# A change to a kernel

A Trainium2 kernel in Tile for eight cores. Each change is traced through the code before it is run; then its result is given, and at the end why.

## The inputs

From the reference program:

~~~python
D_MODEL = 1024
BATCH = 1
SEQ = 1024
DEPTH = 1
CHUNK = 64
D_MIX = D_MODEL
D_CONV = D_MIX // 2
CONV_GROUPS = 8
CONV_WIDTH = 31
HEAD_DIM = 64
N_HEADS = (D_MIX - D_CONV) // HEAD_DIM
N_KV = 2
GROUP = N_HEADS // N_KV
WINDOW = 128
WINDOW_CHUNKS = WINDOW // CHUNK
IN_COLS = 2 * D_CONV + N_HEADS * HEAD_DIM + 2 * N_KV * HEAD_DIM
N_EXPERTS = 32
TOP_K = 4
D_FF = D_MODEL
SWIGLU_LIMIT = 7.0
SWIGLU_ALPHA = 1.702
EXPERT_BLOCK = 128
EPS = 1e-5
kernel_name = "hybrid_conformer_swa_sink_moe_block"
_drawn_inputs = setup_float32
def setup_float32(seed: int = 0) -> dict:
    key = jax.random.key(0)
    ks = jax.random.split(key, 20)
    f32 = jnp.float32
    nrm = lambda k, shape, s: jax.random.normal(k, shape, f32) * s
    return {
        "x": nrm(ks[0], (BATCH, SEQ, D_MODEL), 1.0),
        "norm1_g": 1.0 + nrm(ks[1], (D_MODEL,), 0.02),
        "w_in": nrm(ks[2], (D_MODEL, IN_COLS), D_MODEL ** -0.5),
        "conv_w": nrm(ks[3], (CONV_WIDTH, D_CONV), CONV_WIDTH ** -0.5),
        "conv_b": nrm(ks[4], (D_CONV,), 0.02),
        "conv_ln_g": 1.0 + nrm(ks[5], (D_CONV,), 0.02),
        "conv_ln_b": nrm(ks[6], (D_CONV,), 0.02),
        "q_norm_g": 1.0 + nrm(ks[7], (HEAD_DIM,), 0.02),
        "k_norm_g": 1.0 + nrm(ks[8], (HEAD_DIM,), 0.02),
        "sinks": nrm(ks[9], (N_HEADS,), 1.0),
        "w_out": nrm(ks[10], (D_MIX, D_MODEL), D_MIX ** -0.5),
        "norm2_g": 1.0 + nrm(ks[11], (D_MODEL,), 0.02),
        "router_w": nrm(ks[12], (D_MODEL, N_EXPERTS), D_MODEL ** -0.5),
        "router_b": nrm(ks[13], (N_EXPERTS,), 0.01),
        "w1": nrm(ks[14], (N_EXPERTS, D_MODEL, 2 * D_FF), D_MODEL ** -0.5),
        "b1": nrm(ks[15], (N_EXPERTS, 2 * D_FF), 0.02),
        "w2": nrm(ks[16], (N_EXPERTS, D_FF, D_MODEL), D_FF ** -0.5),
        "b2": nrm(ks[17], (N_EXPERTS, D_MODEL), 0.02),
    }
def setup_float32(seed=0):
    import zlib
    import numpy as np
    out = dict(_drawn_inputs(seed))
    spreads = {}
    factors = {'q_norm_g': 6.055, 'k_norm_g': 3.577, 'sinks': 4.121, 'b1': 5.498, 'b2': 6.289}
    for name, (base, spread) in spreads.items():
        noise = np.random.default_rng([zlib.crc32(name.encode()), seed]).standard_normal(out[name].shape)
        drawn = base * np.exp(spread * noise) if base else spread * noise
        out[name] = __import__('jax').numpy.asarray(drawn.astype(out[name].dtype))
    for name, factor in factors.items():
        out[name] = (out[name] * factor).astype(out[name].dtype)
    return out
def setup_inputs():
    return {k: jnp.asarray(v).astype(jnp.bfloat16) for k, v in setup_float32(0).items()}
~~~

## The kernel

This version passes the check below. Parts that the changes do not touch are left out, as marked.

~~~python
import numpy as np
import ml_dtypes
import concourse.bass as bass
from concourse import mybir
from concourse.libnrt import PhysicalAddress, get_dma_mask_from_physical
from concourse.replica_groups import logical_to_physical_core_id
BF = mybir.dt.bfloat16
F32 = mybir.dt.float32
U32 = mybir.dt.uint32
I32 = mybir.dt.int32
ET = mybir.EngineType
AF = mybir.ActivationFunctionType
OP = mybir.AluOpType
AX = mybir.AxisListType
GROUPS = [list(range(8))]
EPS = 1e-5
W = 32
NE = 4
def input_shard_spec():
    return {}
def kernel(tc, ins, outs):
    nc = tc.nc
    out = outs[0]
    PS = bass.MemoryType.PSUM
    V, S, P, T, G = nc.vector, nc.scalar, nc.sync, nc.tensor, nc.gpsimd
# ... lines 26 to 37 left out
    pid = nc.sync.partition_id()
    pidg = nc.gpsimd.partition_id()
    from contextlib import ExitStack
    with ExitStack() as es:
        big = es.enter_context(tc.tile_pool(name="big", bufs=1))
        wk = es.enter_context(tc.tile_pool(name="wk", bufs=1))
        pa = es.enter_context(tc.tile_pool(name="pa", bufs=5, space=PS))
        pcp = es.enter_context(tc.tile_pool(name="pcp", bufs=1, space=PS))
        pt = es.enter_context(tc.tile_pool(name="pt", bufs=2, space=PS))
        def bank():
            return pa.tile([128, 512], F32, name="bank")
        def tbank():
            return pt.tile([128, 1024], BF, name="tbank")
        es.enter_context(tc.manual_schedule(engines={ET.PE, ET.Activation, ET.DVE, ET.SP}))
        front = es.enter_context(ExitStack())
        front.enter_context(tc.manual_schedule(engines={ET.Pool}))
# ... lines 54 to 56 left out
        F = 2 * K48
        D = 3 * K48
        M = 3 * K48 + 32768
        r0 = [R0]
        def early(shape, dtype, name):
            n = int(np.prod(shape[1:])) * (4 if dtype in (F32, U32, I32) else 2)
            t = big.tile(shape, dtype, name=name, offset=r0[0])
            r0[0] += (n + 31) // 32 * 32
            assert r0[0] <= R0 + 8192
            return t
        xb = big.tile([128, 1024], BF, name="xb", offset=M)
        xa = big.tile([128, 1024], BF, name="xa", offset=F + 30720)
        w_qkv = [big.tile([128, 2, 768], BF, name=f"w_qkv{i}", offset=F + 3072 * i) for i in range(4)]
        w_cv = [big.tile([128, 4, 1024], BF, name=f"w_cv{i}", offset=F + 12288 + 8192 * i) for i in range(2)]
        w_o = [big.tile([128, 4, 1024], BF, name=f"w_o{i}", offset=F + 32768 + 8192 * i) for i in range(2)]
        win = ins["w_in"].rearrange("(k p) f -> p k f", p=128)
        wout = ins["w_out"].rearrange("(k p) f -> p k f", p=128)
        cb = wk.tile([128, 512], BF, name="cb")
        ident, tri, iota, ones = cb[:, 0:128], cb[:, 128:256], cb[:, 256:288], cb[:, 384:512]
# ... lines 76 to 78 left out
        S.dma_start(out=cb[:], in_=c_bf[:])
        S.dma_start(out=w_qkv[0][:], in_=win[:, 0:2, 1024:1792])
        S.dma_start(out=rowsA[0:8, :], in_=ins["norm1_g"][:].rearrange("(r c) -> r c", c=128))
        S.dma_start(out=rowsB[:], in_=ins["conv_w"][:, :].flatten().rearrange("(r c) -> r c", c=128))
# ... lines 83 to 86 left out
        flag = wk.tile([64, 1], F32, name="flag")
# ... lines 88 to 94 left out
        G.dma_start(out=rowsA[8:16, :], in_=ins["norm2_g"][:].rearrange("(r c) -> r c", c=128))
        G.dma_start(out=rowsA[16:80, :], in_=ins["b1"][bass.ds(pidg * 4, 4), :].rearrange("e (r c) -> (e r) c", c=128))
        G.dma_start(out=rowsA[80:81, 0:64], in_=ins["q_norm_g"][:].rearrange("(r c) -> r c", r=1))
        G.dma_start(out=rowsA[81:82, 0:64], in_=ins["k_norm_g"][:].rearrange("(r c) -> r c", r=1))
# ... lines 99 to 104 left out
        G.dma_start(out=cvb[:], in_=ins["conv_b"][:].rearrange("(r c) -> r c", r=1))
        lngb = big.tile([128, 2, 512], BF, name="lngb", offset=M + 14336)
        G.dma_start(out=lngb[:, 0, :], in_=ins["conv_ln_g"][:].rearrange("(r c) -> r c", r=1).partition_broadcast(128))
        G.dma_start(out=lngb[:, 1, :], in_=ins["conv_ln_b"][:].rearrange("(r c) -> r c", r=1).partition_broadcast(128))
        rwt = early([128, 8, 32], BF, "rwt")
        G.dma_start(out=rwt[:], in_=ins["router_w"].rearrange("(k p) f -> p k f", p=128))
        rbt = early([128, 32], BF, "rbt")
        G.dma_start(out=rbt[:], in_=ins["router_b"][:].rearrange("(r c) -> r c", r=1).partition_broadcast(128))
        b2t = big.tile([32, 1024], BF, name="b2t", offset=M + 16384)
        G.dma_start(out=b2t[:], in_=ins["b2"][:, :])
# ... lines 115 to 117 left out
        for e in range(NE):
            base = (e % 3) * K48
            w1t.append([big.tile([128, 2048], BF, name=f"w1_{e}_{k}", offset=base + 4096 * k) for k in range(8)])
            w2t.append([big.tile([128, 2, 1024], BF, name=f"w2_{e}_{k}", offset=base + 32768 + 4096 * k) for k in range(4)])
        gate = [None]
        def gated(load):
            if gate[0] is not None:
                tc.add_manual_dep(load.ins, gate[0].ins.name,
                                  mybir.DependencyInfo(mybir.DependencyClass.Sync, mybir.DependencyReason.DATA),
                                  reason="the exchange goes before the later experts' weights")
        def load_w1(e, ks=range(8)):
            src1 = ins["w1"][bass.ds(pid * 4 + e, 1)].rearrange("o (k p) f -> p (o k) f", p=128)
            for k in ks:
                gated(P.dma_start(out=w1t[e][k][:], in_=src1[:, k, :]))
        def load_w2(e):
            src2 = ins["w2"][bass.ds(pid * 4 + e, 1)].rearrange("o (k p) f -> p (o k) f", p=128)
            for k in range(4):
                gated(P.dma_start(out=w2t[e][k][:], in_=src2[:, 2 * k:2 * k + 2, :]))
        g2b = big.tile([128, 1024], BF, name="g2b", offset=M + 12288)
# ... lines 137 to 140 left out
        nhalf = wk.tile([128, 16], F32, name="nhalf")
        V.memset(nhalf[:], -0.5)
        onesf = big.tile([128, 128], F32, name="onesf", offset=D + 32256)
# ... lines 144 to 146 left out
        oi = wk.tile([1, 9, 4], I32, name="oi")
        V.memset(oi[:], 0)
        xls, xgs, sgs = [], [], []
        for lst, nme in ((xls, "xl"), (xgs, "xg"), (sgs, "sg")):
            for i in range(3 if nme == "xl" else 2):
                t = wk.tile([128, 256], BF, name=f"{nme}{i}")
                V.memset(t[:], 0.0)
                lst.append(t)
        yc = wk.tile([128, 2, 4, 256], BF, name="yc")
        V.memset(yc[:], 0.0)
        vA = wk.tile([128, 82], F32, name="vA")
        vB = early([128, 124], BF, "vB")
        g1m = wk.tile([128, 8], F32, name="g1m")
        uh = big.tile([128, 8, 192], BF, name="uh", offset=R1)
        ul = big.tile([128, 8, 192], BF, name="ul", offset=R1 + 3072)
        uc = big.tile([128, 8, 160], BF, name="uc", offset=R1 + 6144)
        junk = big.tile([128, 1024], BF, name="junk", offset=F + 28672)
# ... lines 164 to 174 left out
        tg = pcp.tile([128, 512], F32, name="pc")
        T.matmul(tg[:, 0:8], lhsT=rowsA[0:8, :], rhs=ident[0:8, 0:8], start=True, stop=True)
        V.tensor_scalar(out=g1m[:], in0=tg[:, 0:8], scalar1=-1.0, scalar2=None, op0=OP.add)
# ... lines 178 to 182 left out
        S.activation(out=uh[:, :, 0:64], in_=t3, func=AF.Copy)
        g1b = g1m[:].unsqueeze(2)
        V.tensor_tensor(out=ul[:, 0:4, 64:192], in0=uh[:, 0:4, 64:192], in1=g1b[:, 0:4].to_broadcast([128, 4, 128]), op=OP.mult)
        V.tensor_tensor(out=ul[:, 4:8, 64:192], in0=uh[:, 4:8, 64:192], in1=g1b[:, 4:8].to_broadcast([128, 4, 128]), op=OP.mult)
        V.tensor_tensor(out=ul[:, :, 0:64], in0=uh[:, :, 0:64], in1=g1b.to_broadcast([128, 8, 64]), op=OP.mult)
        V.tensor_copy(vB[:], tb1[:, 512:636])
        V.tensor_tensor(out=uc[:], in0=uh[:, :, 32:192], in1=ul[:, :, 32:192], op=OP.add)
        e2 = wk.tile([128, 2], F32, name="e2")
        ms = wk.tile([128, 2], F32, name="ms")
        rab = wk.tile([128, 2], F32, name="rab")
        for i, src in ((1, xb), (0, xa)):
            S.activation(out=junk[:], in_=src[:], func=AF.Square, accum_out=ms[:, i:i + 1])
        V.tensor_scalar(out=ms[:], in0=ms[:], scalar1=1.0 / 1024, scalar2=EPS, op0=OP.mult, op1=OP.add)
        V.tensor_scalar(out=e2[:], in0=ms[:], scalar1=64 * EPS, scalar2=None, op0=OP.mult)
        G.tensor_tensor(out=rab[:], in0=ms[:], in1=nhalf[:, 0:2], op=OP.pow)
        ra, rb = rab[:, 0:1], rab[:, 1:2]
        diag = big.tile([128, 4, 31, 128], BF, name="diag", offset=D)
# ... lines 200 to 202 left out
        onS = [(1, 16), (1, 20)]
        def taps(eng, ct, t0):
            tn = min(4, 31 - t0)
            if eng is S:
                for t in range(t0, t0 + tn):
                    S.activation(out=diag[:, ct, t, :], in_=ident, func=AF.Copy, scale=vBf[:, t * 4 + ct:t * 4 + ct + 1])
                return
            eng.tensor_tensor(out=diag[:, ct, t0:t0 + tn, :], in0=ident.unsqueeze(1).to_broadcast([128, tn, 128]),
                              in1=vB3[:, ct, t0:t0 + tn].unsqueeze(2).to_broadcast([128, tn, 128]), op=OP.mult)
        dgb = big.tile([128, 128], F32, name="dgb", offset=D + 31744)
# ... lines 213 to 219 left out
        V.tensor_scalar(out=dgb[:], in0=identf[:], scalar1=rb, scalar2=0.5, op0=OP.mult, op1=OP.mult)
        V.tensor_scalar(out=dga[:], in0=identf[0:64, 0:64], scalar1=ra[0:64, :], scalar2=0.5, op0=OP.mult, op1=OP.mult)
        V.tensor_scalar(out=dga[:], in0=dga[:], scalar1=flag[:], scalar2=None, op0=OP.mult)
# ... lines 223 to 243 left out
        gqk = wk.tile([64, 1], F32, name="gqk")
        V.tensor_scalar(out=gqk[:], in0=vA[0:64, 80:81], scalar1=vA[0:64, 81:82], scalar2=8.0, op0=OP.mult, op1=OP.mult)
        sinkf = early([128, 4], F32, "sinkf")
        V.tensor_copy(sinkf[:], sinkr[:])
        b1l = wk.tile([128, 64], F32, name="b1l")
        V.tensor_scalar(out=b1l[:], in0=vA[:, 16:80], scalar1=1.0, scalar2=None, op0=OP.add)
        pb = pcp.tile([128, 512], F32, name="pc")
# ... lines 251 to 253 left out
        S.activation(out=rbh[:], in_=pb[:, 0:160], func=AF.Copy)
        ssq = wk.tile([128, 12], F32, name="ssq")
        sq = big.tile([128, 512], F32, name="sq", offset=M + 10240)
        sq2 = big.tile([128, 256], F32, name="sq2", offset=R1 + 15104)
        rq = wk.tile([128, 12], F32, name="rq")
        qn = big.tile([128, 8, 64], F32, name="qn", offset=R1 + 9984)
        kn = big.tile([128, 2, 2, 64], F32, name="kn", offset=R1 + 12032)
        S.activation(out=sq2[:, 0:128], in_=pskA[:, 0:128], func=AF.Square)
        S.activation(out=sq2[:, 128:256], in_=pskB[:, 0:128], func=AF.Square)
        V.tensor_reduce(out=ssq[:, 8:12], in_=sq2[:].rearrange("p (h d) -> p h d", d=64), axis=AX.X, op=OP.add)
        k3 = ssq[:, 8:12].rearrange("p (i g) -> p i g", i=2)
        V.tensor_tensor(out=k3, in0=k3, in1=e2[:].unsqueeze(2).to_broadcast([128, 2, 2]), op=OP.add)
        G.tensor_tensor(out=rq[:, 8:12], in0=ssq[:, 8:12], in1=nhalf[:, 0:4], op=OP.pow)
        S.activation(out=sq[:], in_=psq[:, 0:512], func=AF.Square)
        V.tensor_reduce(out=ssq[:, 0:8], in_=sq[:].rearrange("p (h d) -> p h d", d=64), axis=AX.X, op=OP.add)
        V.tensor_scalar(out=ssq[:, 0:8], in0=ssq[:, 0:8], scalar1=e2[:, 1:2], scalar2=None, op0=OP.add)
        G.tensor_tensor(out=rq[:, 0:8], in0=ssq[:, 0:8], in1=nhalf[:, 0:8], op=OP.pow)
# ... lines 271 to 281 left out
        z = big.tile([128, 4, 160], BF, name="z", offset=R1 + 8704)
        kT = big.tile([64, 2, 2, 128], F32, name="kT", offset=R1 + 4096)
        qT = big.tile([64, 2, 8, 64], F32, name="qT", offset=R1)
        rb2 = rbh[:].unsqueeze(1).to_broadcast([128, 2, 160])
        gss = [big.tile([128, 2, 160], F32, name=f"gs{cp}", offset=F + 9216 + 1280 * cp) for cp in range(2)]
        def conv_in(cp):
            pv, pg = bank(), bank()
            for part, ps in ((1, pg), (0, pv)):
                for c2 in range(2):
                    col = part * 512 + (cp * 2 + c2) * 128
                    for k in range(8):
                        T.matmul(ps[:, c2 * 160:(c2 + 1) * 160], lhsT=w_cv[k // 4][:, k % 4, col:col + 128], rhs=uc[:, k, :],
                                 start=(k == 0), stop=(k == 7))
            return pv, pg
        def gate_a(cp, pg):
            V.tensor_tensor(out=gss[cp][:], in0=pg[:, 0:320].rearrange("p (c t) -> p c t", c=2), in1=rb2, op=OP.mult)
            S.activation(out=gss[cp][:], in_=gss[cp][:], func=AF.Tanh)
        def gate_b(cp, pv):
            V.scalar_tensor_tensor(out=gss[cp][:], in0=gss[cp][:], scalar=1.0, in1=rb2, op0=OP.add, op1=OP.mult)
            V.tensor_tensor(out=z[:, cp * 2:cp * 2 + 2, :], in0=gss[cp][:], in1=pv[:, 0:320].rearrange("p (c t) -> p c t", c=2), op=OP.mult)
        pv0, pg0 = conv_in(0)
        gate_a(0, pg0)
        V.tensor_tensor(out=qn[:], in0=psq[:, 0:512].rearrange("p (h d) -> p h d", d=64),
                        in1=rq[:, 0:8].unsqueeze(2).to_broadcast([128, 8, 64]), op=OP.mult)
# ... lines 306 to 310 left out
        S.activation(out=kT[:].rearrange("p a g c -> p (a g c)"), in_=tk[0:64, 0:512], func=AF.Copy, scale=gqk[:])
        for hh in range(2):
# ... lines 313 to 323 left out
        mx = wk.tile([128, 2, 4], F32, name="mx")
        nmx = wk.tile([128, 2, 4], F32, name="nmx")
        den = wk.tile([128, 2, 4], F32, name="den")
        esk = wk.tile([128, 2, 4], F32, name="esk")
        ex = big.tile([128, 2, 4, 128], BF, name="ex", offset=R1 + 13056)
        pn = big.tile([128, 2, 4, 128], BF, name="pn", offset=R1 + 6144)
        pT = big.tile([128, 2, 4, 128], BF, name="pT", offset=R1 + 9984)
        mixT = big.tile([128, 8, 128], BF, name="mixT", offset=M + 2048)
# ... lines 332 to 338 left out
        for c in range(2):
            sc = scs[c]
            V.tensor_reduce(out=mx[:, c, :], in_=sc[:].rearrange("p (h c) -> p h c", h=4), axis=AX.X, op=OP.max)
            V.tensor_tensor(out=mx[:, c, :], in0=mx[:, c, :], in1=sinkf[:], op=OP.max)
            V.tensor_scalar(out=nmx[:, c, :], in0=mx[:, c, :], scalar1=-1.0, scalar2=None, op0=OP.mult)
            for hp in range(4):
                S.activation(out=ex[:, c, hp, :], in_=sc[:, hp * 128:(hp + 1) * 128], func=AF.Exp,
# ... lines 346 to 348 left out
        rwf = early([128, 8, 32], F32, "rwf")
        V.tensor_tensor(out=rwf[:], in0=rwt[:], in1=g2T.unsqueeze(2).to_broadcast([128, 8, 32]), op=OP.mult)
        for c in range(2):
            V.tensor_tensor(out=den[:, c, :], in0=den[:, c, :], in1=esk[:, c, :], op=OP.add)
            V.reciprocal(out=den[:, c, :], in_=den[:, c, :])
            V.tensor_tensor(out=pn[:, c], in0=ex[:, c], in1=den[:, c, :].unsqueeze(2).to_broadcast([128, 4, 128]), op=OP.mult)
        st = wk.tile([128, 4, 6], F32, name="st")
        mv = wk.tile([128, 2], F32, name="mv")
        rl = wk.tile([128, 1], F32, name="rl")
        pc = pcp.tile([128, 512], F32, name="pc")
        def conv(ct):
            acc = pc[:, ct * 128:(ct + 1) * 128] if ct < 3 else pc3[:, 0:128]
            T.matmul(acc, lhsT=ones[0:1, :], rhs=cvb[:, ct * 128:(ct + 1) * 128], start=True, stop=False)
            for tap in range(31):
                T.matmul(acc, lhsT=z[:, ct, 2 + tap:130 + tap], rhs=diag[:, ct, tap, :],
                         start=False, stop=(tap == 30))
        pc3 = bank()
        for ct in range(3):
            conv(ct)
        for c in range(2):
            tb = tbank()
            for hp in range(4):
                T.transpose(tb[:, hp * 128:(hp + 1) * 128], pn[:, c, hp, :], ident)
            S.activation(out=pT[:, c].rearrange("p a b -> p (a b)"), in_=tb[:, 0:512], func=AF.Copy)
        for ct in range(3):
            V.bn_stats(out=st[:, ct, :], in_=pc[:, ct * 128:(ct + 1) * 128])
        conv(3)
        V.bn_stats(out=st[:, 3, :], in_=pc3[:, 0:128])
        V.bn_aggr(out=mv[:], in_=st[:])
        V.tensor_scalar(out=rl[:], in0=mv[:, 1:2], scalar1=EPS, scalar2=None, op0=OP.add)
        G.tensor_tensor(out=rl[:], in0=rl[:], in1=nhalf[:, 0:1], op=OP.pow)
        ovs = []
        for c in range(2):
            ov = bank()
            ovs.append(ov)
            for hp in range(4):
                T.matmul(ov[:, hp * 128:(hp + 1) * 128], lhsT=vv[c][:, hp // 2, :, :], rhs=pT[:, c, hp, :], start=True, stop=True)
            for h2 in range(2):
                S.activation(out=mixT[h2 * 64:(h2 + 1) * 64, 4:8, c * 64:(c + 1) * 64],
                             in_=ov[h2 * 64:(h2 + 1) * 64, :].rearrange("p (h a t) -> p h a t", h=4, a=2)[:, :, h2, :], func=AF.Copy)
        ph = [bank(), bank()]
        for n in range(2):
            T.matmul(ph[n][:], lhsT=ident, rhs=xb[:, n * 512:(n + 1) * 512], start=True, stop=False)
        for k in range(4, 8):
            for n in range(2):
                T.matmul(ph[n][:], lhsT=mixT[:, k, :], rhs=w_o[k // 4][:, k % 4, n * 512:(n + 1) * 512], start=False, stop=False)
        y1 = big.tile([128, 512], F32, name="y1", offset=F)
        th = big.tile([128, 512], F32, name="th", offset=F + 2048)
        zs = big.tile([128, 512], BF, name="zs", offset=F + 4096)
        hv = [(slice(0, 384), pc[:, 0:384]), (slice(384, 512), pc3[:, 0:128])]
        for v_, src in hv:
            V.scalar_tensor_tensor(out=y1[:, v_], in0=src, scalar=mv[:, 0:1], in1=lngb[:, 0, v_], op0=OP.subtract, op1=OP.mult)
        hv = [slice(0, 256), slice(256, 512)]
        for v_ in hv:
            V.scalar_tensor_tensor(out=y1[:, v_], in0=y1[:, v_], scalar=rl[:], in1=lngb[:, 1, v_], op0=OP.mult, op1=OP.add)
            S.activation(out=th[:, v_], in_=y1[:, v_], func=AF.Tanh, scale=0.5)
        for i, v_ in enumerate(hv):
            V.scalar_tensor_tensor(out=zs[:, v_], in0=th[:, v_], scalar=1.0, in1=y1[:, v_], op0=OP.add, op1=OP.mult)
            tbz = tbank()
            for c2 in range(2):
                ct = 2 * i + c2
                T.transpose(tbz[:, c2 * 128:(c2 + 1) * 128], zs[:, ct * 128:(ct + 1) * 128], ident)
            S.activation(out=mixT[:, 2 * i:2 * i + 2, :].rearrange("p a b -> p (a b)"), in_=tbz[:, 0:256], func=AF.Copy, scale=0.5)
        for k in range(4):
            for n in range(2):
                T.matmul(ph[n][:], lhsT=mixT[:, k, :], rhs=w_o[0][:, k, n * 512:(n + 1) * 512], start=False, stop=(k == 3))
        h = big.tile([128, 1024], F32, name="h", offset=M + 4096)
        hT = big.tile([128, 8, 128], F32, name="hT", offset=F + 5120)
        vn = big.tile([128, 1024], BF, name="vn", offset=M + 8192)
        vcols = [slice(0, 512), slice(512, 768), slice(768, 1024)]
        vall = [big.tile([128, 8, v_.stop - v_.start], BF, name=f"vall{v_.start}", offset=D + 16 * v_.start) for v_ in vcols]
        msg = wk.tile([128, 32], BF, name="msg")
        msga = wk.tile([128, 8, 4], BF, name="msga")
        gb = es.enter_context(ExitStack())
        cc = gb.enter_context(tc.collective(replica_groups=GROUPS, shared_outs=[t[:] for t in vall] + [msga[:]], sems=4))
        to_wait = []
        def to_all(i, dst, src, **how):
            how = how or dict(repeat="R p f -> S p R f")
            to_wait.append((cc.sems[i], cc.remote_dma_broadcast_einops(dst, src, remote_sem=cc.sems[i], **how), dst))
        ss2 = wk.tile([128, 2], F32, name="ss2")
        r2 = wk.tile([128, 1], F32, name="r2")
# ... lines 430 to 433 left out
        V.tensor_tensor(out=r2[:], in0=ss2[:, 0:1], in1=ss2[:, 1:2], op=OP.add)
        V.tensor_scalar(out=r2[:], in0=r2[:], scalar1=1.0 / 1024, scalar2=EPS, op0=OP.mult, op1=OP.add)
        G.tensor_tensor(out=r2[:], in0=r2[:], in1=nhalf[:, 0:1], op=OP.pow)
        for n in range(2):
            ps = bank()
            for k in range(4):
                T.transpose(ps[:, k * 128:(k + 1) * 128], h[:, (n * 4 + k) * 128:(n * 4 + k + 1) * 128], identf[:])
            dst = hT[:, n * 4:(n + 1) * 4, :].rearrange("p a b -> p (a b)")
            if n == 0:
                V.tensor_copy(dst, ps[:])
            else:
                S.activation(out=dst, in_=ps[:], func=AF.Copy)
            v_ = slice(n * 512, (n + 1) * 512)
            V.scalar_tensor_tensor(out=vn[:, v_], in0=h[:, v_], scalar=r2[:], in1=g2b[:, v_], op0=OP.mult, op1=OP.mult)
        for i in range(2):
            to_all(i, vall[i][:], vn[:, vcols[i]])
        pl = bank()
        for k in range(8):
            T.matmul(pl[:, 0:32], lhsT=hT[:, k, :], rhs=rwf[:, k, :], start=(k == 0), stop=(k == 7))
        lg = early([128, 32], F32, "lg")
        V.scalar_tensor_tensor(out=lg[:], in0=pl[:, 0:32], scalar=r2[:], in1=rbt[:], op0=OP.mult, op1=OP.add)
        m8 = early([128, 8], F32, "m8")
        V.max(out=m8[:], in_=lg[:])
        i8 = early([128, 8], U32, "i8")
        V.max_index(out=i8[:], in_max=m8[:], in_values=lg[:])
        i8f = early([128, 8], F32, "i8f")
        V.tensor_copy(i8f[:], i8[:])
        oh = early([128, 32, 4], F32, "oh")
        V.tensor_tensor(out=oh[:], in0=iota.unsqueeze(2).to_broadcast([128, 32, 4]),
                        in1=i8f[:, 0:4].unsqueeze(1).to_broadcast([128, 32, 4]), op=OP.is_equal)
        mskb = early([128, 32], BF, "mskb")
        with nc.allow_low_precision("0 or 1"):
            V.tensor_reduce(out=mskb[:], in_=oh[:], axis=AX.X, op=OP.add)
        pr = bank()
        T.matmul(pr[:, 0:32], lhsT=tri, rhs=mskb[:], start=True, stop=True)
        rk = early([128, 32], F32, "rk")
        V.tensor_scalar(out=rk[:], in0=mskb[:], scalar1=-1000.0, scalar2=1000.0, op0=OP.mult, op1=OP.add)
        gate[0] = V.tensor_tensor(out=msg[:], in0=rk[:], in1=pr[:, 0:32], op=OP.add)
        to_all(3, msga[:], msg[:].rearrange("p (s f) -> p s f", f=4), rearrange="R p S f -> S p R f")
        to_all(2, vall[2][:], vn[:, vcols[2]])
        for sem, inc, dst in to_wait:
            cc.wait_inc(sem, inc, acquire=[dst])
        gb.close()
        ge = early([128, 32], F32, "ge")
        nm = wk.tile([128, 1], F32, name="nm")
        V.tensor_scalar(out=nm[:], in0=m8[:, 0:1], scalar1=-1.0, scalar2=None, op0=OP.mult)
        S.activation(out=ge[:], in_=lg[:], func=AF.Exp, bias=nm[:])
        gm = early([128, 32], F32, "gm")
        gs = wk.tile([128, 1], F32, name="gsum")
        V.scalar_tensor_tensor(out=gm[:], in0=ge[:], scalar=1.0, in1=mskb[:], op0=OP.mult, op1=OP.mult, accum_out=gs[:])
        V.reciprocal(out=gs[:], in_=gs[:])
        gt = wk.tile([128, 32], BF, name="gt")
        V.tensor_scalar(out=gt[:], in0=gm[:], scalar1=gs[:], scalar2=None, op0=OP.mult)
        XC = 3 * K48 + 16384
        spot = [XC]
        def late(shape, dtype, name):
            n = int(np.prod(shape[1:])) * (4 if dtype in (F32, U32, I32) else 2)
            t = big.tile(shape, dtype, name=name, offset=spot[0])
            spot[0] += (n + 31) // 32 * 32
            assert spot[0] <= XC + 16384
            return t
        wmb = bank()
        for i in range(5):
            T.matmul(wmb[:], lhsT=ident, rhs=cb[:], start=True, stop=True)
        key = late([1, 32], F32, "key")
        pcnt = bank()
        T.matmul(pcnt[0:1, 0:32], lhsT=ones[:, 0:1], rhs=mskb[:], start=True, stop=True)
        V.scalar_tensor_tensor(out=key[:], in0=pcnt[0:1, 0:32], scalar=float(W), in1=cb[0:1, 257:289], op0=OP.is_gt, op1=OP.mult)
        top = late([1, 16], F32, "top")
        ov = late([1, 18], I32, "ov")
        V.max(out=top[:, 0:8], in_=key[:])
        V.tensor_copy(ov[:, 0:1], top[:, 0:1])
        worst = nc.values_load(ov[0:1, 0:1], min_val=0, max_val=32, skip_runtime_bounds_check_because="1 + an expert's index, or 0")
        WX = 128 - W
        with tc.If(worst > 0):
            V.match_replace(out=key[:], in_to_replace=top[:, 0:8], in_values=key[:], imm_value=0.0)
            V.max(out=top[:, 8:16], in_=key[:])
            V.tensor_copy(ov[:, 0:16], top[:])
            V.tensor_scalar(out=top[:], in0=top[:], scalar1=0.5, scalar2=None, op0=OP.is_gt)
            nov = late([1, 1], F32, "nov")
            V.tensor_reduce(out=nov[:], in_=top[:], axis=AX.X, op=OP.add)
            V.tensor_copy(ov[:, 16:17], nov[:])
            times = nc.values_load(ov[0:1, 16:17], min_val=1, max_val=16, skip_runtime_bounds_check_because="512 / 33 < 16")
            with tc.For_i(0, times, 1) as it:
                e1 = nc.values_load(ov[0:1, bass.ds(it, 1)], engines=[ET.SP, ET.DVE], min_val=1, max_val=32,
                                    skip_runtime_bounds_check_because="1 + an expert's index")
                ex_ = e1 - 1
                wa = [big.tile([128, 2048], BF, name=f"wa{k}", offset=F + 4096 * k) for k in range(8)]
                wb = [big.tile([128, 2, 1024], BF, name=f"wb{k}", offset=F + 32768 + 4096 * k) for k in range(4)]
                b1r = late([16, 128], BF, "b1r")
                P.dma_start(out=b1r[:], in_=ins["b1"][bass.ds(ex_, 1), :].rearrange("o (r c) -> (o r) c", c=128))
                srca = ins["w1"][bass.ds(ex_, 1)].rearrange("o (k p) f -> p (o k) f", p=128)
                srcb = ins["w2"][bass.ds(ex_, 1)].rearrange("o (k p) f -> p (o k) f", p=128)
                for k in range(8):
                    P.dma_start(out=wa[k][:], in_=srca[:, k, :])
                for k in range(4):
                    P.dma_start(out=wb[k][:], in_=srcb[:, 2 * k:2 * k + 2, :])
                tb = tbank()
                T.transpose(tb[:, 0:16], b1r[:], ident[0:16, 0:16])
                b1x = late([128, 16], F32, "b1x")
                V.tensor_copy(b1x[:], tb[:, 0:16])
                V.tensor_scalar(out=b1x[:, 8:16], in0=b1x[:, 8:16], scalar1=1.0, scalar2=None, op0=OP.add)
                pk = late([128, WX], BF, "pk")
                V.tensor_tensor(out=pk[:], in0=cb[:, 256 + W:384], in1=msg[:, bass.ds(ex_, 1)].to_broadcast([128, WX]), op=OP.is_equal)
                pkg = late([128, WX], BF, "pkg")
                V.tensor_tensor(out=pkg[:], in0=pk[:], in1=gt[:, bass.ds(ex_, 1)].to_broadcast([128, WX]), op=OP.mult)
                xx = late([128, 8, WX], BF, "xx")
                for hh in range(2):
                    ps = bank()
                    for k in range(4):
                        T.matmul(ps[:, k * WX:(k + 1) * WX], lhsT=vn[:, (hh * 4 + k) * 128:(hh * 4 + k + 1) * 128], rhs=pk[:], start=True, stop=True)
                    V.tensor_copy(xx[:, hh * 4:hh * 4 + 4, :], ps[:, 0:4 * WX].rearrange("p (k w) -> p k w", k=4))
                ax = late([128, 8, WX], BF, "ax")
                xgx, xlx, sgx = (late([128, WX], BF, n_) for n_ in ("xgx", "xlx", "sgx"))
                for j in range(8):
                    ps = bank()
                    for part in range(2):
                        for k in range(8):
# ... lines 552 to 558 left out
                tb = tbank()
                T.transpose(tb[0:WX, 0:128], pkg[:], ident)
                ct_ = late([WX, 128], BF, "ct_")
                S.activation(out=ct_[:], in_=tb[0:WX, 0:128], func=AF.Copy)
                yx = late([WX, 1024], BF, "yx")
                for n in range(2):
                    ps = bank()
                    for j in range(8):
                        T.matmul(ps[0:WX, :], lhsT=ax[:, j, :], rhs=wb[j // 2][:, j % 2, n * 512:(n + 1) * 512], start=(j == 0), stop=(j == 7))
                    S.activation(out=yx[:, n * 512:(n + 1) * 512], in_=ps[0:WX, :], func=AF.Copy)
                    ps = bank()
                    T.matmul(ps[:], lhsT=ct_[:], rhs=yx[:, n * 512:(n + 1) * 512], start=True, stop=True)
                    V.tensor_tensor(out=h[:, n * 512:(n + 1) * 512], in0=ps[:], in1=h[:, n * 512:(n + 1) * 512], op=OP.add)
        S.activation(out=sgs[0][:, 0:1], in_=nhalf[:, 0:1], func=AF.Sigmoid)
        front.close()
        load_w1(1, range(4, 8))
        load_w2(1)
        load_w1(2)
        load_w2(2)
        sel = big.tile([128, 32, W], BF, name="sel", offset=M + 10240)
        xc = [[big.tile([128, 4, 256], BF, name=f"xc{e}{hh}", offset=XC + 4096 * e + 2048 * hh) for hh in range(2)] for e in range(NE)]
        actc = big.tile([128, 8, 256], BF, name="actc", offset=M + 8192)
        ys = big.tile([128, 2, 4, 2, 8, 16], BF, name="ys", offset=M + 12288)
        mlt = wk.tile([128, 8, 4], BF, name="mlt")
        pick = wk.tile([128, NE, 8, W], BF, name="pick")
        def offsets():
            V.tensor_scalar(out=mlt[:], in0=msga[:], scalar1=float(W), scalar2=None, op0=OP.is_lt)
            po = bank()
            for s in range(8):
                T.matmul(po[0:1, 4 * s:32].rearrange("p (a b) -> p a b", b=4), lhsT=ones[:, 0:1],
                         rhs=mlt[:, s, :].unsqueeze(1).to_broadcast([128, 8 - s, 4]), start=(s == 0), stop=(s == 7))
            pick_one(0)
            V.tensor_copy(oi[:, 1:8, :].rearrange("p a b -> p (a b)"), po[0:1, 0:28])
            V.tensor_scalar(out=oi[:, 8, :], in0=po[0:1, 28:32], scalar1=16.0, scalar2=None, op0=OP.max)
        def pick_one(e):
            V.tensor_tensor(out=pick[:, e], in0=iota.unsqueeze(1).to_broadcast([128, 8, W]),
                            in1=msga[:, :, e:e + 1].to_broadcast([128, 8, W]), op=OP.is_equal)
        bounds = dict(min_val=0, max_val=256 - W, skip_runtime_bounds_check_because="sums of at most 7 counts clamped to 32")
        nb = dict(min_val=16, max_val=256, skip_runtime_bounds_check_because="sum of 8 counts clamped to 32")
        PEt, At, Vt = ET.PE, ET.Activation, ET.DVE
        offs, sr = {}, {}
        ysends = []
        def dyn(ap, et, e):
            return ap.shape_from_register(sr[et, e])
        def load_offs(e):
            _, offs[e] = nc.values_load_multi_w_load_instructions(oi[0:1, 0:8, e], engines=[Vt, At], **bounds)
        def vtok(s, k):
            i = 0 if k < 4 else k // 2 - 1
            c = k * 128 - vcols[i].start
            return vall[i][:, s, c:c + 128]
        def gather_mm(e, b):
            s0, k0 = 4 * (b // 2), 4 * (b % 2)
            ps = bank()
            for i in range(4):
                for k in range(4):
                    T.matmul(ps[:, i * 128 + k * 32:i * 128 + (k + 1) * 32], lhsT=vtok(s0 + i, k0 + k),
                             rhs=pick[:, e, s0 + i, :], start=True, stop=True)
            return ps
        def gather_out(e, b, ps):
            for i in range(4):
                dst = xc[e][b % 2][:, :, bass.ds(offs[e][4 * (b // 2) + i], W)]
                src = ps[:, i * 128:(i + 1) * 128].rearrange("p (k w) -> p k w", k=4)
                if b % 2 == 0:
                    V.tensor_copy(dst, src)
                else:
                    S.activation(out=dst, in_=src, func=AF.Copy)
        def spread(e, half, srcs, ks=slice(0, 4)):
            for s in srcs:
                V.tensor_copy(ys[:, half, ks, :, s, :],
                              yc[:, half, ks, bass.ds(offs[e][s], W)].rearrange("p k (h r) -> p k h r", h=2))
        def w1_mm(e, j):
            ps = bank()
            for part in range(2):
                col = part * 1024 + j * 128
                for k in range(8):
                    T.matmul(dyn(ps[:, part * 256:(part + 1) * 256], PEt, e), lhsT=w1t[e][k][:, col:col + 128],
                             rhs=dyn(xc[e][k // 4][:, k % 4, :], PEt, e), start=(k == 0), stop=(k == 7))
            return ps
        def act_a(e, j, ps):
            bc = 16 + e * 16 + j
            V.tensor_scalar(out=dyn(xgs[j % 2][:], Vt, e), in0=dyn(ps[:, 0:256], Vt, e), scalar1=vA[:, bc:bc + 1], scalar2=7.0, op0=OP.add, op1=OP.min)
            S.activation(out=dyn(xls[j % 3][:], At, e), in_=dyn(ps[:, 256:512], At, e), func=AF.Identity, bias=b1l[:, e * 16 + 8 + j:e * 16 + 9 + j])
        def act_b(e, j):
            xl, xg, sg = xls[j % 3], xgs[j % 2], sgs[j % 2]
            S.activation(out=sg[:], in_=xg[:], func=AF.Sigmoid, scale=1.702)
            V.tensor_scalar(out=xl[:], in0=xl[:], scalar1=8.0, scalar2=-6.0, op0=OP.min, op1=OP.max)
        def act_m(e, j):
            xl, xg = xls[j % 3], xgs[j % 2]
            V.tensor_tensor(out=xl[:], in0=xl[:], in1=xg[:], op=OP.mult)
        def act_c(e, j):
            V.tensor_tensor(out=actc[:, j, :], in0=sgs[j % 2][:], in1=xls[j % 3][:], op=OP.mult)
        def give_back(e, cols=slice(0, 1024), sem=None):
            sem = cc.sems[e if sem is None else sem]
            inc = cc.remote_dma_broadcast_einops(yr[e][:, :, cols], ysends[e][:, :, cols], remote_sem=sem,
                                                 rearrange="R (S r) f c -> S (R r) f c")
            return lambda: cc.wait_inc(sem, inc, acquire=[yr[e][:, :, cols]])
        if True:
            offsets()
            load_offs(0)
            gps = [gather_mm(0, b) for b in (0, 2, 1, 3)]
            for b, ps in zip((0, 2, 1, 3), gps):
                gather_out(0, b, ps)
            for eng, et in ((V, Vt), (T, PEt), (S, At)):
                _, nv = nc.values_load_multi_w_load_instructions(oi[0:1, 8, :], engines=[et], **nb)
                for e in range(NE):
                    eng.move_shape([eng.shape_register(e)], [[(1, nv[e])]])
                    sr[et, e] = eng.shape_register(e)
                    if et != PEt:
                        eng.move_shape([eng.shape_register(4 + e)], [[(1, nv[e]), (256, 2)]])
                        sr[et, e, 2] = eng.shape_register(4 + e)
            V.tensor_tensor(out=sel[:], in0=iota.unsqueeze(1).to_broadcast([128, 32, W]),
                            in1=msg[:].unsqueeze(2).to_broadcast([128, 32, W]), op=OP.is_equal)
            cT = big.tile([128, 8, 8, 16], BF, name="cT", offset=M + 2048)
            sel4 = sel[:].rearrange("p (R e) (h r) -> p h e R r", e=4, h=2)
            gth3 = gt[:].rearrange("p (R e) -> p e R", e=4)
            for hh in range(2):
                G.tensor_tensor(out=cT[:, hh * 4:(hh + 1) * 4, :, :], in0=sel4[:, hh],
                                in1=gth3.unsqueeze(3).to_broadcast([128, 4, 8, 16]), op=OP.mult)
            def w2_piece(e, p):
                ps = bank()
                for i in range(2):
                    d = 2 * p + i
                    for j in range(8):
                        T.matmul(dyn(ps[:, i * 256:(i + 1) * 256], PEt, e), lhsT=w2t[e][j // 2][:, j % 2, d * 128:(d + 1) * 128],
                                 rhs=dyn(actc[:, j, :], PEt, e), start=(j == 0), stop=(j == 7))
                et = (Vt, At)[p % 2]
                dst = yc[:, p // 2, (p % 2) * 2:(p % 2) * 2 + 2, :].shape_from_register(sr[et, e, 2])
                src = ps[:].rearrange("p (a b) -> p a b", a=2).shape_from_register(sr[et, e, 2])
                if et == Vt:
                    V.tensor_copy(dst, src)
                else:
                    S.activation(out=dst, in_=src, func=AF.Copy)
            def rows(e, half, both=False):
                if half == 0:
                    ysends.append(big.tile([128, 2, 1024], BF, name=f"ysend{e}", offset=XC + 4096 * e))
                cols = slice(half * 512, (half + 1) * 512)
                tb = tbank()
                tbs = [tb, tbank()] if both else [tb, tb]
                for hh in range(2):
                    for k in range(4):
                        T.transpose(tbs[hh][:, hh * 512 + k * 128:hh * 512 + (k + 1) * 128],
                                    ys[:, half, k, hh].rearrange("p s r -> p (s r)"), ident)
                if both:
                    S.activation(out=ysends[e][:, 0, cols], in_=tbs[0][:, 0:512], func=AF.Copy)
                    V.tensor_copy(ysends[e][:, 1, cols], tbs[1][:, 512:1024])
                else:
                    S.activation(out=ysends[e][:, :, cols], in_=tb[:].rearrange("p (h c) -> p h c", h=2), func=AF.Copy)
            yr = []
            def combine_early(n):
                T.matmul(pf[n][:], lhsT=gT[:], rhs=b2t[:, n * 512:(n + 1) * 512], start=True, stop=False)
                for e in range(2):
                    for hh in range(2):
                        T.matmul(pf[n][:], lhsT=cmb[:, hh * 4 + e, :], rhs=yr[e][:, hh, n * 512:(n + 1) * 512], start=False, stop=False)
            for e in range(NE):
                for j in range(8):
                    ps = w1_mm(e, j)
                    act_a(e, j, ps)
                    if j > 0:
                        act_b(e, j - 1)
                    if j > 1:
                        act_c(e, j - 2)
                    if j > 0:
                        act_m(e, j - 1)
                    if j < 2 and e > 0:
                        spread(e - 1, 1, range(4 * j, 4 * j + 4))
                    if j == 1 and e + 1 < NE:
                        pick_one(e + 1)
                    if j == 2 and e + 1 < NE:
                        load_offs(e + 1)
                act_b(e, 7)
                act_c(e, 6)
                act_m(e, 7)
                act_c(e, 7)
                if e == 0:
                    cmb = big.tile([128, 8, 128], BF, name="cmb", offset=M)
                    tb = tbank()
                    for f in range(8):
                        T.transpose(tb[:, f * 128:(f + 1) * 128], cT[:, f, :, :].rearrange("p a b -> p (a b)"), ident)
                    S.activation(out=cmb[:].rearrange("p a b -> p (a b)"), in_=tb[:], func=AF.Copy)
                    gT = wk.tile([32, 128], BF, name="gT")
                    tb = tbank()
                    T.transpose(tb[0:32, 0:128], gt[:], ident)
                    S.activation(out=gT[:], in_=tb[0:32, 0:128], func=AF.Copy)
                if e > 0:
                    rows(e - 1, 0)
                    rows(e - 1, 1)
                if e == 3:
                    back = [give_back(2)]
                    for wait in front_back:
                        wait()
                if e + 1 < NE:
                    for b in range(4):
                        gather_out(e + 1, b, gather_mm(e + 1, b))
                for p in range(4):
                    if e == 3 and p == 2:
                        spread(3, 0, range(8))
                    w2_piece(e, p)
                    if e < 3 and p == 2:
                        spread(e, 0, range(8))
                    if e == 3 and p == 2:
                        rows(3, 0)
                        back.append(give_back(3, slice(0, 512), 3))
                        spread(3, 1, range(8), slice(0, 2))
                    if e == 3 and p == 3:
                        spread(3, 1, range(8), slice(2, 4))
                        pf = [bank(), bank()]
                        combine_early(0)
                        rows(3, 1, True)
                        back.append(give_back(3, slice(512, 1024), 4))
                        combine_early(1)
                if e == 0:
                    load_w1(3)
                    load_w2(3)
                if e == 1:
                    every = [big.tile([128, 8, 512], BF, name=f"every{n}", offset=K48 + 16384 + 8192 * n) for n in range(2)]
                    yr = [big.tile([128, 2, 1024], BF, name=f"yr{i}", offset=K48 + 4096 * i) for i in range(NE)]
                if e == 2:
                    rb = es.enter_context(ExitStack())
                    cc = rb.enter_context(tc.collective(replica_groups=GROUPS, shared_outs=[t[:] for t in yr + every], sems=7))
                    front_back = [give_back(0), give_back(1)]
            for wait in back:
                wait()
        outv = out[0].rearrange("(r p) f -> p r f", p=128)
        obs = []
        for n in range(2):
            for hh in range(2):
                T.matmul(pf[n][:], lhsT=cmb[:, hh * 4 + 2, :], rhs=yr[2][:, hh, n * 512:(n + 1) * 512], start=False, stop=False)
        for n in range(2):
            for hh in range(2):
                T.matmul(pf[n][:], lhsT=cmb[:, hh * 4 + 3, :], rhs=yr[3][:, hh, n * 512:(n + 1) * 512], start=False, stop=(hh == 1))
            ob = big.tile([128, 512], BF, name=f"ob{n}", offset=3 * K48 + 1024 * n)
            V.tensor_tensor(out=ob[:], in0=pf[n][:], in1=h[:, n * 512:(n + 1) * 512], op=OP.add)
            obs.append(ob)
        for arm in tc.SwitchCoreId([ET.Pool], n=128):
            rank = arm.logical % 8
            first = arm.logical - rank
            for n in range(2):
                if rank:
                    to = PhysicalAddress.from_phys(logical_to_physical_core_id(first, 0), node_id=arm.node_id_4)
                    cc.remote_dma(every[n][:, rank, :], obs[n][:], remote_sem=cc.sems[5 + n], pid=to.pnc, routing_id=to.rid,
                                  dma_engine_mask=get_dma_mask_from_physical(arm.pa.phys, to.phys))
                else:
                    total = sum(get_dma_mask_from_physical(logical_to_physical_core_id(first + r, 0), arm.pa.phys).bit_count()
                                for r in range(1, 8))
                    cc.wait_inc(cc.sems[5 + n], total, acquire=[every[n][:]])
        rb.close()
        with tc.If(pid == 0):
            for n in range(2):
                P.dma_start(out=outv[:, 0:1, n * 512:(n + 1) * 512], in_=obs[n][:].unsqueeze(1))
                P.dma_start(out=outv[:, 1:8, n * 512:(n + 1) * 512], in_=every[n][:, 1:8, :])
~~~

## The check

Each version is built for the chip and then run in the instruction-level simulator with its race detector on. The run must end, and the outputs must be finite and agree with the reference within bounds. A version can fail by a data race, a semaphore race, a deadlock, NaN or inf, wrong values, a read of memory that it has not written, or a refusal by the build. The simulator fills memory that was never written with NaN and refuses most reads of bytes that still belong to an earlier tile. Tile gives a tile its slot at its first write; tiles of one tag take their slots in the order in which the code first writes them, while other ready work may be reordered; a deadlock over slots is found when the kernel is built.

## Change 1, to the kernel above

~~~diff
--- before.py
+++ after.py
@@ -492,12 +492,12 @@
             spot[0] += (n + 31) // 32 * 32
             assert spot[0] <= XC + 16384
             return t
-        wmb = bank()
-        for i in range(5):
-            T.matmul(wmb[:], lhsT=ident, rhs=cb[:], start=True, stop=True)
         key = late([1, 32], F32, "key")
         pcnt = bank()
         T.matmul(pcnt[0:1, 0:32], lhsT=ones[:, 0:1], rhs=mskb[:], start=True, stop=True)
+        wmb = pcp.tile([128, 512], F32, name="pc")
+        for i in range(5):
+            T.matmul(wmb[:], lhsT=ident, rhs=cb[:], start=True, stop=True)
         V.scalar_tensor_tensor(out=key[:], in0=pcnt[0:1, 0:32], scalar=float(W), in1=cb[0:1, 257:289], op0=OP.is_gt, op1=OP.mult)
         top = late([1, 16], F32, "top")
         ov = late([1, 18], I32, "ov")
@@ -622,10 +622,10 @@
                     V.tensor_copy(dst, src)
                 else:
                     S.activation(out=dst, in_=src, func=AF.Copy)
-        def spread(e, half, srcs, ks=slice(0, 4)):
+        def spread(e, half, srcs, eng=None):
             for s in srcs:
-                V.tensor_copy(ys[:, half, ks, :, s, :],
-                              yc[:, half, ks, bass.ds(offs[e][s], W)].rearrange("p k (h r) -> p k h r", h=2))
+                (S.copy if eng is S else V.tensor_copy)(ys[:, half, :, :, s, :],
+                              yc[:, half, :, bass.ds(offs[e][s], W)].rearrange("p k (h r) -> p k h r", h=2))
         def w1_mm(e, j):
             ps = bank()
             for part in range(2):
@@ -658,22 +658,28 @@
             gps = [gather_mm(0, b) for b in (0, 2, 1, 3)]
             for b, ps in zip((0, 2, 1, 3), gps):
                 gather_out(0, b, ps)
+            nvs = {}
+            def length(eng, et, e):
+                if et not in nvs:
+                    _, nvs[et] = nc.values_load_multi_w_load_instructions(oi[0:1, 8, :], engines=[et], **nb)
+                eng.move_shape([eng.shape_register(e)], [[(1, nvs[et][e])]])
+                sr[et, e] = eng.shape_register(e)
+                if et != PEt:
+                    eng.move_shape([eng.shape_register(4 + e)], [[(1, nvs[et][e]), (256, 2)]])
+                    sr[et, e, 2] = eng.shape_register(4 + e)
             for eng, et in ((V, Vt), (T, PEt), (S, At)):
-                _, nv = nc.values_load_multi_w_load_instructions(oi[0:1, 8, :], engines=[et], **nb)
-                for e in range(NE):
-                    eng.move_shape([eng.shape_register(e)], [[(1, nv[e])]])
-                    sr[et, e] = eng.shape_register(e)
-                    if et != PEt:
-                        eng.move_shape([eng.shape_register(4 + e)], [[(1, nv[e]), (256, 2)]])
-                        sr[et, e, 2] = eng.shape_register(4 + e)
-            V.tensor_tensor(out=sel[:], in0=iota.unsqueeze(1).to_broadcast([128, 32, W]),
-                            in1=msg[:].unsqueeze(2).to_broadcast([128, 32, W]), op=OP.is_equal)
+                length(eng, et, 0)
+            for e in range(1, NE):
+                length(T, PEt, e)
             cT = big.tile([128, 8, 8, 16], BF, name="cT", offset=M + 2048)
-            sel4 = sel[:].rearrange("p (R e) (h r) -> p h e R r", e=4, h=2)
-            gth3 = gt[:].rearrange("p (R e) -> p e R", e=4)
-            for hh in range(2):
-                G.tensor_tensor(out=cT[:, hh * 4:(hh + 1) * 4, :, :], in0=sel4[:, hh],
-                                in1=gth3.unsqueeze(3).to_broadcast([128, 4, 8, 16]), op=OP.mult)
+            def choose():
+                V.tensor_tensor(out=sel[:], in0=iota.unsqueeze(1).to_broadcast([128, 32, W]),
+                                in1=msg[:].unsqueeze(2).to_broadcast([128, 32, W]), op=OP.is_equal)
+                sel4 = sel[:].rearrange("p (R e) (h r) -> p h e R r", e=4, h=2)
+                gth3 = gt[:].rearrange("p (R e) -> p e R", e=4)
+                for hh in range(2):
+                    G.tensor_tensor(out=cT[:, hh * 4:(hh + 1) * 4, :, :], in0=sel4[:, hh],
+                                    in1=gth3.unsqueeze(3).to_broadcast([128, 4, 8, 16]), op=OP.mult)
             def w2_piece(e, p):
                 ps = bank()
                 for i in range(2):
@@ -681,7 +687,7 @@
                     for j in range(8):
                         T.matmul(dyn(ps[:, i * 256:(i + 1) * 256], PEt, e), lhsT=w2t[e][j // 2][:, j % 2, d * 128:(d + 1) * 128],
                                  rhs=dyn(actc[:, j, :], PEt, e), start=(j == 0), stop=(j == 7))
-                et = (Vt, At)[p % 2]
+                et = (Vt, At)[p % 2] if (e, p) != (3, 3) else Vt
                 dst = yc[:, p // 2, (p % 2) * 2:(p % 2) * 2 + 2, :].shape_from_register(sr[et, e, 2])
                 src = ps[:].rearrange("p (a b) -> p a b", a=2).shape_from_register(sr[et, e, 2])
                 if et == Vt:
@@ -725,6 +731,11 @@
                         pick_one(e + 1)
                     if j == 2 and e + 1 < NE:
                         load_offs(e + 1)
+                    if j == 3 and e + 1 < NE:
+                        length(V, Vt, e + 1)
+                        length(S, At, e + 1)
+                    if j == 4 and e == 0:
+                        choose()
                 act_b(e, 7)
                 act_c(e, 6)
                 act_m(e, 7)
@@ -758,9 +769,9 @@
                     if e == 3 and p == 2:
                         rows(3, 0)
                         back.append(give_back(3, slice(0, 512), 3))
-                        spread(3, 1, range(8), slice(0, 2))
                     if e == 3 and p == 3:
-                        spread(3, 1, range(8), slice(2, 4))
+                        spread(3, 1, range(5, 8), S)
+                        spread(3, 1, range(5))
                         pf = [bank(), bank()]
                         combine_early(0)
                         rows(3, 1, True)
@@ -789,13 +800,12 @@
             ob = big.tile([128, 512], BF, name=f"ob{n}", offset=3 * K48 + 1024 * n)
             V.tensor_tensor(out=ob[:], in0=pf[n][:], in1=h[:, n * 512:(n + 1) * 512], op=OP.add)
             obs.append(ob)
-        for arm in tc.SwitchCoreId([ET.Pool], n=128):
-            rank = arm.logical % 8
-            first = arm.logical - rank
-            for n in range(2):
+            for arm in tc.SwitchCoreId([ET.Pool], n=128):
+                rank = arm.logical % 8
+                first = arm.logical - rank
                 if rank:
                     to = PhysicalAddress.from_phys(logical_to_physical_core_id(first, 0), node_id=arm.node_id_4)
-                    cc.remote_dma(every[n][:, rank, :], obs[n][:], remote_sem=cc.sems[5 + n], pid=to.pnc, routing_id=to.rid,
+                    cc.remote_dma(every[n][:, rank, :], ob[:], remote_sem=cc.sems[5 + n], pid=to.pnc, routing_id=to.rid,
                                   dma_engine_mask=get_dma_mask_from_physical(arm.pa.phys, to.phys))
                 else:
                     total = sum(get_dma_mask_from_physical(logical_to_physical_core_id(first + r, 0), arm.pa.phys).bit_count()
~~~

### Trace

1. Hunks in order.
 - a: `wmb` leaves `bank()` (pool `pa`, 5 banks) for `pcp.tile(..., name="pc")` (1 bank) and is issued after `pcnt`.
 - b: `spread` loses `ks`, gains `eng`; touches `ys`, `yc`, registers `offs`.
 - c: `length` loads the counts once per engine and sets shape registers piecemeal; the writes of `sel` and `cT` go into `choose()`.
 - d: `w2_piece(3, 3)` evacuates on the Vector engine.
 - e: in the expert loop, `length` is called at j == 3 and `choose()` at j == 4 of e == 0.
 - f: the last spreads go to S for s = 5..7 and V for s = 0..4, after piece 3.
 - g: `SwitchCoreId` goes inside the `n` loop, sending `ob`.

2. Hunk a. Does the one `pc` slot come free? Its earlier tiles are `tg`, `pb` and the convolution `pc`. The last printed readers of that `pc` are `V.scalar_tensor_tensor(out=y1[:, v_], in0=src, ...)`, long before. PE issues the `wmb` matmuls after `pcnt`, and nothing those old V reads need lies behind them. The write is 512 fp32 columns, 2 KiB, exactly one bank, so PSUM stays at 5 + 1 + 2 = 8 banks. `wmb` is never read, and its release depends on its matmuls alone. The `pa` rotation has one tile fewer; `po` plus the four `gps` banks make 5, and `po` is drained by V before V's first `gather_out`. This closes.

3. Hunk b. Is the S form legal? `S.copy` takes out and in positionally, both in SBUF as [128, 4, 2, 16]. The offset registers come from `engines=[Vt, At]`, so the Activation engine owns a copy of `offs[3]`, loaded at e == 2, j == 2. All remaining callers pass three arguments or `S` as the fourth; no caller passes a slice any longer. Closed by `load_offs`.

4. Hunk c, first part. Is every shape register set before use?
 - Before the loop: `length(V, Vt, 0)`, `length(T, PEt, 0)`, `length(S, At, 0)`, then PE for e = 1, 2, 3. The first call per engine fills `nvs[et]` with four values.
 - At e = 0, j = 3: V and S get e = 1, including register 4 + 1 for `sr[et, 1, 2]`. At e = 1, j = 3: e = 2. At e = 2, j = 3: e = 3. At e = 3 the test `e + 1 < NE` is false.
 - First uses: `act_a(1, 0, ps)` and `w2_piece(1, 0)`, both after. `w2_piece(3, 3)` on V uses `sr[Vt, 3, 2]`, set at e = 2.
 Three count values per engine live longer, beside 16 offsets at e = 0, j = 2. The register limit is not printed, and the Trainium skill does not say it.

5. Hunks c and e: where does `sel` now lie while it is first written? The declarations are unchanged, in bytes per partition:
 - `sel = big.tile([128, 32, W], BF, ..., offset=M + 10240)`: 32 × 32 × 2 = 2048, so M+10240 to M+12288.
 - `actc = big.tile([128, 8, 256], BF, ..., offset=M + 8192)`: 8 × 256 × 2 = 4096, so M+8192 to M+12288.
 - `ys` at M+12288, 2 × 4 × 2 × 8 × 16 × 2 = 4096; it begins where both end.
 Thus `sel` is the upper half of `actc`, the columns of j = 4..7. Before the change this was a succession: `sel` was written, G read it into `cT`, and only then did the loop write `actc`.

6. The loop by hand for e = 0 on V.
 - j = 0: `act_a(0, 0)`. No `actc` write.
 - j = 1: `act_a(0, 1)`, `act_b(0, 0)`, `act_m(0, 0)`. None.
 - j = 2: `act_c(0, 0)`: `V.tensor_tensor(out=actc[:, j, :], ...)`. This is the first write of `actc`, so `actc` takes M+8192 to M+12288 here.
 - j = 3: `act_c(0, 1)`.
 - j = 4: `act_c(0, 2)`, `act_m(0, 3)`, then `choose()`, whose first instruction is `V.tensor_tensor(out=sel[:], ...)`. This is the first write of `sel`.
 - j = 5: `act_c(0, 3)`; j = 6: `act_c(0, 4)`, the first element at M+10240.
 By element addresses the timing fits: `actc[:, 4, :]` is not yet written when `sel` is. Does that help? A tile gets and holds its place as a whole, from first write until all its accessors are done. `actc` is one tile for all experts.

7. Who must finish before `actc` frees its place? Its accessors are `act_c(0, 0)` to `act_c(0, 7)` on V, the matmuls with `rhs=dyn(actc[:, j, :], PEt, e)` in `w2_piece(0, ..)`, and the same for e = 1, 2, 3 up to `w2_piece(3, 3)`. All V accesses from `act_c(0, 3)` on come behind the `sel` write in code order. V is in `tc.manual_schedule(engines={ET.PE, ET.Activation, ET.DVE, ET.SP})`, so the scheduler has no leave to move `act_c(0, 3)` in front of `sel`. The cycle is: the `sel` write waits for the release of `actc`; the release waits for `act_c(0, 3)`; `act_c(0, 3)` stands behind the `sel` write on V.

8. Could the order of declaration save it, since `sel` is declared before `actc`? No: the place goes out at the first write, not at the call of `tile`, and the first write of `actc` is two trips of j earlier. Could `sel` have been moved or `actc` split in a left-out part? Both declarations are printed, with no omission between, and the diff does not touch them. The cycle stands regardless of data and is found when the kernel is built.

9. Remaining part of `choose()`: `cT` at M+2048 to M+4096 is over the dead `mixT`; G writes it from `sel` and `gt`, both SBUF, and the transposes into `cmb` come after j = 7. Nothing further arises there beyond the wait on `sel`.

10. Hunks d and f. `w2_piece(3, 3)` writes `yc[:, 1, 2:4]` on V from PSUM, a legal read of one PSUM input. S then reads `yc[:, 1]` for s = 5..7 and V for s = 0..4; the writes into `ys` differ in s, hence are disjoint bytes, and the reads of `yc` may overlap harmlessly. `rows(3, 1, True)` follows both, with dependencies tracked by Tile. Sound by itself.

11. Hunk g. For n = 0, ranks 1..7 send `ob0` against `cc.sems[5]`; rank 0 waits for `total` on the same semaphore. For n = 1 it is `sems[6]`. Seven semaphores exist, `sems=7`. The Pool wait on rank 0 holds back nothing that the other ranks' sends need, and `pf[1]` is on PE and V. `obs` is still filled for the final store. Closes.

12. Weighing. The shape registers, the S copies, the warm-up bank and the split send all hold up on the printed lines. The one fault is the late first write of `sel` inside the live `actc`, certain on every schedule because V keeps its code order. Should the allocator not hold `actc` whole, the bytes would in fact be used in a workable sequence, which leaves a small chance of a pass or of a stale-tile refusal. The forecast is a slot deadlock found by the build.

Verdict before the run: it deadlocks (chance of passing: 6 in 100).

### Result

The version deadlocked.

~~~text
concourse.bass_interp.DeadlockException: Deadlock detected!
Tile yr0_2246 (needed by I-2666, InstRemoteDMABroadcastHostgenTriggerAnt from kernel.py::788) is waiting for a slot of tag 'offset=49152 bytes=4096 bufs=1 align_bytes=32' of pool 'big' (bufs=1); all of that tag's slots are held by w1_1_0_179.
Tile yr1_2247 (needed by I-2666, InstRemoteDMABroadcastHostgenTriggerAnt from kernel.py::788) is waiting for a slot of tag 'offset=53248 bytes=4096 bufs=1 align_bytes=32' of pool 'big' (bufs=1); all of that tag's slots are held by w1_1_1_180.
Tile yr2_2248 (needed by I-2666, InstRemoteDMABroadcastHostgenTriggerAnt from kernel.py::788) is waiting for a slot of tag 'offset=57344 bytes=4096 bufs=1 align_bytes=32' of pool 'big' (bufs=1); all of that tag's slots are held by w1_1_2_181.
Tile yr3_2249 (needed by I-2666, InstRemoteDMABroadcastHostgenTriggerAnt from kernel.py::788) is waiting for a slot of tag 'offset=61440 bytes=4096 bufs=1 align_bytes=32' of pool 'big' (bufs=1); all of that tag's slots are held by w1_1_3_182.
Tile every0_2244 (needed by I-2666, InstRemoteDMABroadcastHostgenTriggerAnt from kernel.py::788) is waiting for a slot of tag 'offset=65536 bytes=8192 bufs=1 align_bytes=32' of pool 'big' (bufs=1); live tiles on the bytes of that tag's free slots: w1_1_4_183, w1_1_5_184.
Tile every1_2245 (needed by I-2666, InstRemoteDMABroadcastHostgenTriggerAnt from kernel.py::788) is waiting for a slot of tag 'offset=73728 bytes=8192 bufs=1 align_bytes=32' of pool 'big' (bufs=1); live tiles on the bytes of that tag's free slots: w1_1_6_185, w1_1_7_186.
Tile sel_1223 (needed by I-1560, InstTensorTensor from kernel.py::676) is waiting for a slot of tag 'offset=190464 bytes=2048 bufs=1 align_bytes=32' of pool 'big' (bufs=1); live tiles on the bytes of that tag's free slots: actc_1232.
[cut]
~~~

## Trying a fix

Step 7 found this fault. The message's `sel_1223` (I-1560, offset 190464, 2048 bytes, that is `M + 10240`) waits on live `actc_1232`, as that step says. The printed `yr` and `every` lines, held by `w1_1` tiles, only follow; the message is cut after `sel`.

~~~diff
--- before.py
+++ after.py
@@ -576,5 +576,5 @@
         load_w1(2)
         load_w2(2)
-        sel = big.tile([128, 32, W], BF, name="sel", offset=M + 10240)
+        sel = big.tile([128, 32, W], BF, name="sel", offset=M + 12288)
         xc = [[big.tile([128, 4, 256], BF, name=f"xc{e}{hh}", offset=XC + 4096 * e + 2048 * hh) for hh in range(2)] for e in range(NE)]
         actc = big.tile([128, 8, 256], BF, name="actc", offset=M + 8192)
~~~

At `M + 12288`, `sel` covers 2048 bytes just past `actc`: over `g2b`, last read in print for `vn`, and under `ys`, first written by `spread(0, 0, range(8))` after `choose()`. That spread waits only for the two Pool reads into `cT`, which need no later Vector work. PSUM stays at 8 banks. Remaining risks are the longer-lived counts beside 16 offsets, left-out users of those bytes, and the `SwitchCoreId` now built twice; none looks likely to fail. Chance of passing: 85 in 100.

The patched version passed the check.

The pass confirms that moving `sel` past `actc` cures the deadlock; it was not run on a chip. No part of the change is given up. "That spread waits only for the two Pool reads" is false: it also waits for the `yc` that `w2_piece` writes. Calling `choose()` at j == 0 or 1 would fit too, untested, but takes back part of the delay. The change's other hunks passed together, none alone.

## Why change 1 failed

The check's text gives the first half of the rule: a tile takes its bytes at its first write. It then holds them whole until its accessors are done, so of overlapping tiles placed by offset, the later one's first write waits for the last use of the one written earlier. The kernel before the change has the same two overlapping offsets. There `sel` was written and read into `cT` before the loop, so it was released before `act_c(0, 0)` first wrote `actc`, and nothing waited in a circle.

On a chip. The build stops while the instructions are being ordered, so no program exists and nothing reaches a chip.

The trace in hindsight. The forecast was right, by the right cause. Steps 5 to 7 decided it.

Step 11 is false in "The Pool wait on rank 0 holds back nothing": there is no Pool wait. Here `cc.wait_inc` without `block_collective=True` executes nothing and makes this core's later accesses of `every[n]` wait. Its conclusion of no cycle there survives.

Step 12 left open whether the allocator holds `actc` whole; the message settles it, since `actc` blocks bytes that only its upper half shares. Step 4's doubt about the register limit is settled by the patched version, whose shape-register code is the same and fits. Step 4's "Three count values per engine live longer" is false for the PE, whose four lengths are all set before the loop; it holds for the Vector and Activation engines.

To carry over. When a tile's first write is moved later, list the tiles whose bytes overlap it and check that none is first-written in between and still has an access that must come after the moved write, by the order of an engine or through a chain of dependencies over several engines; unused elements inside a live tile do not free its bytes.
